# A change to a kernel

A Trainium2 kernel in raw Bass. Each change is traced through the code before it is run; then its result is given, and at the end why.

## The inputs

From the reference program:

~~~python
D_MODEL = 2048
BATCH = 1
SEQ = 256
DEPTH = 1
DEC_BATCH = 8
DEC_SEQ = 8
PAST_LEN = 256
PAGE_SIZE = 128
F32 = jnp.float32
N_META = 16
RMS_EPS = 1e-6
M_H = 4
M_DK = 128
M_DV = 256
M_CHUNK = 64
F_BIAS_INIT = 3.0
A_H = 8
A_DH = 128
IDX_H = 16
IDX_D = 64
TOPK_MAX = 256
Q_BLOCK = 128
REL_BUCKETS = 32
REL_MAX_DIST = 128
PEER_H = 8
PEER_DQ = 256
N_KEYS = 128
N_EXPERTS = N_KEYS * N_KEYS
PEER_TOPK = 16
PEER_BLOCK = 128
IN_SPLITS = (M_H * M_DK, M_H * M_DK, M_H * M_DV, M_H * M_DV, M_H, M_H,
             A_H * A_DH, A_H * A_DH, A_H * A_DH, IDX_H * IDX_D, IDX_D, IDX_H)
P_IN = sum(IN_SPLITS)
MIX = M_H * M_DV + A_H * A_DH
kernel_name = 'mlstm_dsa_peer_hybrid_step'
_drawn_inputs = setup_inputs
def setup_inputs(seed: int = 0) -> dict:
    key = jax.random.key(seed)
    ks = jax.random.split(key, 24)
    n_pages = PAST_LEN // PAGE_SIZE
    n_used = DEC_BATCH * n_pages
    n_pool = n_used + max(1, n_used // 4)
    def nrm(k, shape, s):
        return jax.random.normal(k, shape, F32) * s
    page_table = jax.random.permutation(ks[8], n_pool)[:n_used].reshape(DEC_BATCH, n_pages).astype(jnp.int32)
    return {
        'x_prompt': nrm(ks[0], (BATCH, SEQ, D_MODEL), 1.0),
        'x_sample': nrm(ks[1], (DEC_BATCH, DEC_SEQ, D_MODEL), 1.0),
        'cache_k': nrm(ks[2], (DEPTH, n_pool, PAGE_SIZE, A_H, A_DH), 1.0),
        'cache_v': nrm(ks[3], (DEPTH, n_pool, PAGE_SIZE, A_H, A_DH), 1.0),
        'cache_kidx': nrm(ks[4], (DEPTH, n_pool, PAGE_SIZE, IDX_D), 1.0),
        'state_C': nrm(ks[5], (DEPTH, DEC_BATCH, M_H, M_DK, M_DV), 0.1),
        'state_n': nrm(ks[6], (DEPTH, DEC_BATCH, M_H, M_DK), 0.1),
        'state_m': nrm(ks[7], (DEPTH, DEC_BATCH, M_H), 1.0),
        'page_table': page_table,
        'meta_tokens': nrm(ks[9], (N_META, D_MODEL), 1.0),
        'rel_bias': nrm(ks[10], (REL_BUCKETS, A_H), 0.5),
        'final_norm_g': 1.0 + nrm(ks[11], (D_MODEL,), 0.02),
        'norm1_g': 1.0 + nrm(ks[12], (DEPTH, D_MODEL), 0.02),
        'w_in': nrm(ks[13], (DEPTH, D_MODEL, P_IN), D_MODEL ** -0.5),
        'b_i': nrm(ks[14], (DEPTH, M_H), 0.1),
        'b_f': F_BIAS_INIT + nrm(ks[15], (DEPTH, M_H), 0.1),
        'mh_norm_g': 1.0 + nrm(ks[16], (DEPTH, M_H * M_DV), 0.02),
        'w_out': nrm(ks[17], (DEPTH, MIX, D_MODEL), MIX ** -0.5),
        'norm2_g': 1.0 + nrm(ks[18], (DEPTH, D_MODEL), 0.02),
        'peer_wq': nrm(ks[19], (DEPTH, D_MODEL, PEER_H * PEER_DQ), D_MODEL ** -0.5),
        'peer_k1': nrm(ks[20], (DEPTH, PEER_H, N_KEYS, PEER_DQ // 2), (PEER_DQ // 2) ** -0.5),
        'peer_k2': nrm(ks[21], (DEPTH, PEER_H, N_KEYS, PEER_DQ // 2), (PEER_DQ // 2) ** -0.5),
        'peer_u': nrm(ks[22], (DEPTH, N_EXPERTS, D_MODEL), D_MODEL ** -0.5),
        'peer_v': nrm(ks[23], (DEPTH, N_EXPERTS, D_MODEL), PEER_H ** -0.5),
    }
def setup_inputs(seed=0):
    import zlib
    import numpy as np
    out = dict(_drawn_inputs(seed))
    spreads = {}
    factors = {'final_norm_g': 8.423, 'b_f': 8.0, 'mh_norm_g': 3.107, 'norm2_g': 3.274}
    for name, (base, spread) in spreads.items():
        noise = np.random.default_rng([zlib.crc32(name.encode()), seed]).standard_normal(out[name].shape)
        drawn = base * np.exp(spread * noise) if base else spread * noise
        out[name] = __import__('jax').numpy.asarray(drawn.astype(out[name].dtype))
    for name, factor in factors.items():
        out[name] = (out[name] * factor).astype(out[name].dtype)
    return out
~~~

## The kernel

This version passes the check below. Parts that the changes do not touch are left out, as marked.

~~~python
from contextlib import ExitStack
import numpy as np
import concourse.bass as bass
from concourse import mybir
ALU = mybir.AluOpType
ACT = mybir.ActivationFunctionType
F32 = mybir.dt.float32
I32 = mybir.dt.int32
U32 = mybir.dt.uint32
FR = mybir.dt.float32r
AX_X = mybir.AxisListType.X
P = 128
D = 2048
KC = D // P
META, SEQ, SB, ST = 16, 256, 8, 8
TP = META + SEQ
TS = SB * ST
T = TP + TS
N = SEQ + TS
MH, DK, DV = 4, 128, 256
AH, DH = 8, 128
IH, ID = 16, 64
# ... lines 23 to 25 left out
KS = PAST + ST
# ... lines 27 to 35 left out
C_IG, C_FG = 3072, 3076
C_AQ, C_AK, C_AV, C_IQ, C_IK, C_IW = 3080, 4104, 5128, 6152, 7176, 7240
J_MQ, J_MK, J_MV, J_MO, J_AQ, J_AK, J_AV, J_IQ = 0, 4, 8, 16, 24, 32, 40, 48
NJ = 56
TILES = NJ + 2
# ... lines 41 to 50 left out
BTW = 400
RW = 528
# ... lines 53 to 56 left out
SEEN = (META + P, TP)
SINCE = (0, 112, 240)
SCORE_AT = (0, 256, 400, 416)
SAMPLE_ORDER = (0, 4, 1, 5, 2, 6, 3, 7)
SAMPLE_BANK = {0: 0, 1: 0, 4: 1, 5: 1, 2: 2, 3: 2, 6: 3, 7: 3}
HD = 1024
HSTEPS = 6
# ... lines 64 to 71 stand in the diff
    nf = np.maximum(rel, 1).astype(np.float32)
    scale = np.float32(np.log(128 / half))
    large = half + (np.log(nf / np.float32(half)).astype(np.float32) / scale * np.float32(BUCKETS - half)).astype(np.int32)
    return np.where(rel < half, rel, np.minimum(large, BUCKETS - 1))
def constants():
    p = np.arange(P)
    out = {}
    out["ident"] = np.eye(P)
    out["ones"] = np.ones((P, P))
    out["iota"] = np.tile(np.arange(P), (P, 1))
    s = np.arange(TP)
    out["causal_p"] = np.stack([np.where(s[None] <= META + 128 * i + p[:, None], 0, NEG) for i in range(2)], 1).reshape(P, -1)
    t = META + np.arange(SEQ)
    out["decay_p"] = np.stack([np.where(c + p[:, None] <= t[None], 0, NEG) for c, _ in NAT[:3]], 1).reshape(P, -1)
    r = np.arange(TS)
    same = r[:, None] // ST == r[None] // ST
    out["decay_s"] = np.where(same & (r[:, None] <= r[None]), 0, NEG)
# ... lines 89 to 95 stand in the diff
    out["pick_b"] = out["pick_b"].reshape(TS, -1)
    out["flip"] = np.eye(P)[::-1]
    out["flip_t"] = np.kron(np.eye(AH), np.eye(ST)[::-1])
    out["bucket_hot"] = np.arange(BUCKETS)[:, None] == bucket_of(271 - np.arange(RW))[None]
    at, packed, col = {}, [], 0
    for name, a in out.items():
        at[name] = (col, a.shape)
        packed.append(np.pad(a.astype(np.float32), ((0, P - a.shape[0]), (0, 0))))
        col += a.shape[1]
    return at, np.concatenate(packed, 1)
def plan_jobs():
# ... lines 107 to 116 left out
    early += [(("wcol",), 4)] + [(("ix", *divmod(k, IH)), 4 + (k + 1) % 4) for k in range(2 * IH)]
# ... lines 118 to 151 left out
def build(nc, a, o, consts, const_at):
# ... lines 153 to 155 left out
    def at(name, offset, shape, dt=F32):
        return nc.alloc_sbuf_tensor_at(name, shape, dt, offset=base + offset, align_bytes=4)
    def sem(name):
        return ctx.enter_context(nc.semaphore(name))
# ... lines 160 to 187 left out
    def tail_sync(sp, out, load_values):
# ... lines 189 to 209 left out
        def broadcast(dst, src, done):
            sp.dma_start(dst[:], bass.AP(tensor=src.tensor, offset=src.offset, ap=[[0, P], [1, D]])).then_inc(S[done], 16)
# ... lines 212 to 389 left out
    def weight_high(act, n):
# ... lines 391 to 393 left out
        nc.scalar.copy(wfh[n % NH][:], raw_row(n)[:]).then_inc(S["wk_hi"], 1)
# ... lines 395 to 397 left out
    def tail_scalar(act, link):
# ... lines 399 to 411 left out
        def one_gelu(r):
# ... lines 413 to 423 left out
            if r not in APART:
# ... lines 425 to 428 left out
                src = ident if t < 2 else ident2[:]
                nc.scalar.activation(diag[n % ND][:, 0:COLS[t]], src, ACT.Copy, scale=dot).then_inc(S["diag_done"], 1)
# ... lines 431 to 437 left out
        def project(g, beside):
# ... lines 439 to 470 left out
            for t in tiles:
                for q in range(4):
                    if g:
                        evacuate(("xt", t, q), x2T[t][:, 4 * q:4 * q + 4, :])
                    else:
                        b = take(act, ("xt", 0, q))
                        nc.scalar.copy(lh[:, 4 * q:4 * q + 4, :], b[:].rearrange("p (n w) -> p n w", n=4)).then_inc(S["lhs_hi"], 1)
# ... lines 478 to 537 left out
    def tail_vector(dve, link):
# ... lines 539 to 551 left out
        def head_step(t, h, u):
# ... lines 553 to 569 left out
            else:
                key_of(1)
                nc.vector.scalar_tensor_tensor(expert[t][:, PK * h:PK * h + PK], slot[:, 0, :], float(NK), slot[:, 1, :], ALU.mult, ALU.add).then_inc(S["e_done"], 1)
# ... lines 573 to 575 left out
        def halves():
# ... lines 577 to 579 left out
            for n in range(2):
                half = slice(TS * n, TS * n + TS)
# ... lines 582 to 584 left out
        def row_mean(t):
# ... lines 586 to 588 left out
            nc.vector.tensor_scalar(ssq[0:w, 0:1], yst[0:w, 0:1], 1.0 / D, EPS, ALU.mult, ALU.add).then_inc(S["sums_ms"], 1)
        def row_out(t):
# ... lines 591 to 594 left out
            for d in range(4):
                part = slice(512 * d, 512 * d + 512)
                ins = nc.vector.scalar_tensor_tensor(h1[t][0:w, part], accs[t][d][0:w, :], yst[0:w, 1:2], gf[0:w, part], ALU.mult, ALU.mult)
                if t == 2 or d == 3:
                    ins.then_inc(S["y_done"], 1)
        def one_dot(r):
# ... lines 601 to 603 left out
            nc.vector.tensor_tensor_reduce(u, u, x2n[t][:], 1.0, 0.0, ALU.mult, ALU.add, dots[t % 2][:, j:j + 1]).then_inc(S["dot_done"], 1)
        def apart(r):
# ... lines 606 to 609 left out
            nc.vector.scalar_tensor_tensor(h1[0][:], rows_in[r % NG][:, D:2 * D], dots[0][:, r:r + 1], h1[0][:], ALU.mult, ALU.add).then_inc(S["apart_done"], 1)
# ... lines 611 to 706 left out
    with ctx:
# ... lines 708 to 712 left out
        small = 7232
        PR = 29696
        CH = T * 4
        projT = at("projT", PR, [P, NJ, T])
        xnat = at("xnat", PR, [P, 3, D])
        WR = PR + NJ * CH
        wring = [at(f"wring{s}", WR + s * 16384, [P, KC, LD]) for s in range(2)]
# ... lines 720 to 722 left out
        NR = WR + 33024 + KC * CH
# ... lines 724 to 727 left out
        xnh = at("xnh", NR + 512, [P, KC, T], FR)
        xnl = at("xnl", WR + 33024, [P, KC, T], FR)
# ... lines 730 to 735 left out
            return c1[0:shape[0], c - NC0:c - NC0 + shape[1]]
        rows = 20992
        mrow = at("mrow", rows, [MH, T])
        rrow = at("rrow", rows + CH, [MH, T])
# ... lines 740 to 746 stand in the diff
        bcum = at("bcum", LATE + 2 * CH, [MH, T])
        li = at("li", LATE + 3 * CH, [MH, T])
        bhot = at("bhot", LATE + 5376, [BUCKETS, RW])
        brow = at("brow", LATE + 7488, [AH, RW])
        bt_raw = at("bt_raw", LATE + 9600, [P, AH, BTW])
        ikT = at("ikT", NR + 38400, [P, T])
# ... lines 753 to 757 left out
        wcol = at("wcol", 3968, [P, 2, IH])
# ... lines 759 to 764 left out
        bi = at("bi", small, [MH, 1])
        bf = at("bf", small + 4, [MH, 1])
        m0 = at("m0", small + 8, [MH, SB])
        pages = at("pages", small + 40, [1, SB * 2], I32)
        nrow = at("nrow", small + 104, [SB * MH, P])
        relb = at("relb", small + 616, [BUCKETS, AH])
        npr = at("npr", small + 648, [P, MH])
        nsa = at("nsa", small + 664, [P, SB * MH])
# ... lines 773 to 853 left out
        bank = [ctx.enter_context(nc.psum_tensor(f"bank{i}", [P, 512], F32)) for i in range(8)]
        accs = [bank[4:8], bank[0:4], bank[4:8]]
        rb_dram = nc.dram_tensor("rb_dram", (AH, RW), F32).ap()
        bank_free = [sem(f"bank_free{i}") for i in range(8)]
        mm_ready = sem("mm_ready")
        S = {n: sem(n) for n in (
            "const_in", "ki_sent", "v_sent", "m_sent", "small_in", "x_in0", "x_in1", "x_in2", "g1_in", "mean_done", "rms_done",
            "gate_rows", "bhot_in", "bt_in", "act_step", "vec_step", "square", "square_used",
            "rnorm_sqrt", "rnorm_done", "xn_done", "xnh_done", "xnl_done", "w_hi", "w_lo", "w_in0", "w_in1",
            "proj_mm", "proj_lo", "proj_hi", "gates", "gates_ln", "rows_done", "rows_exp",
# ... lines 864 to 874 left out
        def take(eng, key):
            eng.wait_ge(mm_ready, JOB[key] + 1)
            return bank[HOME[key]]
        def give(ins, key):
            return ins.then_inc(bank_free[HOME[key]], 1)
        def evacuated(eng, key):
            eng.wait_ge(bank_free[HOME[key]], TURN[key] + 1)
        def banks_idle(eng, key, which=range(8)):
            for b in which:
                n = sum(1 for k in JOB if HOME[k] == b and JOB[k] <= JOB[key])
# ... lines 885 to 895 stand in the diff
        block = ctx.enter_context(nc.Block())
        outs_sent = [0]
        @block.sync
        def _(sp):
            def out(dst, src):
                outs_sent[0] += 1
# ... lines 902 to 910 stand in the diff
                    dst, src = wring[b % 2][:], a["w_in"][0].rearrange("(k p) n -> p k n", p=P)[:, :, col:col + LD]
                sp.dma_start(dst, src).then_inc(S[f"w_in{b % 2}"], 16)
            sp.dma_start(c0[:], consts[:, 0:NC0]).then_inc(S["const_in"], 16)
            xp, xs, mt = a["x_prompt"][0], a["x_sample"].rearrange("b t d -> (b t) d"), a["meta_tokens"]
            sp.dma_start(xnat[0:META, 0, :], mt).then_inc(S["x_in0"], 16)
            sp.dma_start(xnat[META:P, 0, :], xp[0:P - META]).then_inc(S["x_in0"], 16)
            g = a["norm1_g"][0]
            sp.dma_start(g1[:], bass.AP(tensor=g.tensor, offset=g.offset, ap=[[0, P], [1, D]])).then_inc(S["g1_in"], 16)
            sp.dma_start(xnat[:, 1, :], xp[P - META:2 * P - META]).then_inc(S["x_in1"], 16)
            sp.dma_start(xnat[0:META, 2, :], xp[2 * P - META:SEQ]).then_inc(S["x_in2"], 16)
            sp.dma_start(xnat[META:META + TS, 2, :], xs).then_inc(S["x_in2"], 16)
# ... lines 922 to 927 left out
            sp.dma_start(bi[:], a["b_i"].rearrange("a h -> h a")).then_inc(S["small_in"], 16)
            sp.dma_start(bf[:], a["b_f"].rearrange("a h -> h a")).then_inc(S["small_in"], 16)
# ... lines 930 to 942 left out
            src = bass.AP(tensor=rb_dram.tensor, offset=rb_dram.offset, ap=[[1, P], [RW, AH], [1, BTW]])
            sp.dma_start(bt_raw[:], src).then_inc(S["bt_in"], 16)
            for h in range(AH):
                src = bass.AP(tensor=rb_dram.tensor, offset=rb_dram.offset + RW * h + 8, ap=[[1, ST], [1, KS]])
                sp.dma_start(bs_raw[ST * h:ST * h + ST], src).then_inc(S["bt_in"], 16)
# ... lines 948 to 965 left out
            def rows_out(name, i, c=None):
                c0_, w_ = NAT[i]
                if i < 3:
                    dst = o[f"{name}_prompt"][0, 0]
                    dst = dst.rearrange("t h d -> t (h d)") if name != "kidx" else dst
                    dst = dst[c0_:c0_ + w_]
                else:
                    dst = o[f"{name}_sample"][0].rearrange("b t h d -> (b t) (h d)") if name != "kidx" \
                        else o[f"{name}_sample"][0].rearrange("b t d -> (b t) d")
                if c is not None:
                    dst = dst[:, c:c + 512]
# ... lines 977 to 1000 left out
            sp.dma_start(o["m_prompt"][0].rearrange("a h -> h a"), mrow[:, TP - 1:TP], allow_slow_non_contiguous=True).then_inc(S["m_sent"], 16)
            sp.dma_start(o["m_sample"][0].rearrange("b h -> h b"),
                         mrow[:, TP:T].rearrange("h (b t) -> h b t", t=ST)[:, :, ST - 1], allow_slow_non_contiguous=True).then_inc(S["m_sent"], 16)
# ... lines 1004 to 1029 left out
        def _(pe):
            def open_bank(key):
                if TURN[key]:
                    pe.wait_ge(bank_free[HOME[key]], TURN[key])
                return bank[HOME[key]]
            def close(mm):
                mm.then_inc(mm_ready, 1)
            def flip(out_, in_, rows):
                return pe.transpose(out_, in_, ident[0:rows, 0:rows])
            def index_step(i, h):
                e = ID * (h % 2)
                t0 = META + P * i
                b = open_bank(("ix", i, h))
                close(pe.matmul(b[:, 0:SEEN[i]], projT[e:e + ID, J_IQ + h // 2, t0:t0 + P], ikT[e:e + ID, 0:SEEN[i]], start=True, stop=True))
            def weight_tile(n):
                w, t0 = tile_width(n), tile_tokens(n)
# ... lines 1046 to 1053 stand in the diff
                    pe.wait_ge(S["gate_rows"], 1)
                for k in range(KC):
                    pe.matmul(dst_, hi[:, k, :], xnh[:, k, t0:T], start=(k == 0), stop=False)
                    pe.matmul(dst_, hi[:, k, :], xnl[:, k, t0:T], start=False, stop=False)
                    mm = pe.matmul(dst_, lo[:, k, :], xnh[:, k, t0:T], start=False, stop=(k == KC - 1))
                mm.then_inc(S["proj_mm"], 1)
            def head_rows(h):
# ... lines 1061 to 1065 left out
                pe.matmul(b[:, 0:N], sel, rrow[:, META:T], start=True, stop=True)
                close(pe.matmul(b[:, N:N + TS], sel, wrow[:, TP:T], start=True, stop=True))
                b = open_bank(("mS", h))
                for j in range(3):
                    c, w = NAT[j]
                    pe.matmul(b[0:w, SCORE_AT[j]:SCORE_AT[j] + SEQ - SINCE[j]], projT[:, J_MK + h, c:c + w], projT[:, J_MQ + h, META + SINCE[j]:TP], start=True, stop=True)
                close(pe.matmul(b[0:TS, SCORE_AT[3]:SCORE_AT[3] + TS], projT[:, J_MK + h, TP:T], projT[:, J_MQ + h, TP:T], start=True, stop=True))
                for f in range(2):
                    b = open_bank(("nV", h, f))
                    for j, (c, w) in enumerate(NAT):
                        mm = flip(b[0:w, j * P:(j + 1) * P], projT[:, J_MV + 2 * h + f, c:c + w], P)
# ... lines 1077 to 1112 left out
            def head_turns(h):
# ... lines 1114 to 1120 left out
                for i in range(2):
                    evacuated(pe, ("mN", h, i))
                    for c in range(2):
                        mm = flip(b[:, (2 * c + i) * P:(2 * c + i + 1) * P], hnorm[i][:, c * P:(c + 1) * P], P)
# ... lines 1125 to 1127 left out
                for c in range(2):
                    flip(b[:, c * TS:(c + 1) * TS], hnormS[:, c * P:(c + 1) * P], TS)
# ... lines 1130 to 1132 left out
            for i, (_, w) in enumerate(XTILES):
                pe.wait_ge(S["xn_done"], i + 1)
                for q in range(4):
                    b = open_bank(("x", i, q))
                    for c in range(4):
                        mm = flip(b[:, c * w:(c + 1) * w], xnat[0:w, i, (4 * q + c) * P:(4 * q + c + 1) * P], w)
                    close(mm)
# ... lines 1140 to 1146 stand in the diff
                        close(pe.matmul(open_bank(("bt", h))[:, 0:BTW], const("flip"), bt_raw[:, h, :], start=True, stop=True))
                if n == HEAD_FIRST - 2:
                    b = open_bank(("cols",))
                    pe.wait_ge(S["rows_done"], 1)
                    pe.wait_ge(S["rows_exp"], 1)
                    for j, (c, w) in enumerate(NAT):
                        mm = flip(b[0:w, MH * j:MH * j + MH], crow[:, c:c + w], MH)
                    for j, (c, w) in enumerate(NTILES):
                        mm = flip(b[0:w, 16 + MH * j:16 + MH * j + MH], erow[:, META + c:META + c + w], MH)
                    close(mm)
                    close(flip(open_bank(("n0",))[:, 0:SB * MH], nrow[:], SB * MH))
                    pe.wait_ge(S["head_zero"], 1)
                if HEAD_FIRST <= n < HEAD_FIRST + 4 * MH:
                    (head_rows, head_sums, head_states, head_turns)[(n - HEAD_FIRST) % 4]((n - HEAD_FIRST) // 4)
# ... lines 1161 to 1167 stand in the diff
                        index_step(*divmod(k, IH))
                weight_tile(n)
                if n == 1:
                    b = open_bank(("gcols",))
                    pe.wait_ge(S["small_in"], 16 * SMALL_LOADS)
                    close(flip(b[:, 0:56], grow[:], 56))
# ... lines 1174 to 1177 left out
            for n in range(TILES - 4, TILES):
# ... lines 1179 to 1181 left out
            for i, (c, w) in enumerate(NAT):
                mm = flip(b[0:w, ID * i:ID * i + ID], ikT[0:ID, c:c + w], ID)
            close(mm)
            for i, (c, w) in enumerate(NAT):
                for q, j in ((2, J_AV), (3, J_AV + 4), (4, J_AK), (5, J_AK + 4)):
                    b = open_bank(("nat", i, q))
                    for n in range(4):
                        mm = flip(b[0:w, n * P:(n + 1) * P], projT[:, j + n, c:c + w], P)
# ... lines 1190 to 1255 left out
            for q in range(SB + 2):
# ... lines 1257 to 1276 left out
                if q == SB:
                    b = open_bank(("sQ",))
                    close(flip(b[0:TS, 0:AH * ST], newS[:], AH * ST))
# ... lines 1280 to 1284 left out
            tail_tensor(pe, open_bank, close, flip)
        @block.scalar
        def _(act):
# ... lines 1288 to 1298 left out
            def token_high(i):
                c, w = XTILES[i]
                for q in range(4):
                    b = take(act, ("x", i, q))
# ... lines 1303 to 1320 stand in the diff
            def index_relu(i, h):
                k = i * IH + h
                if k >= 3:
                    act.wait_ge(S["relu_used"], k - 2)
                b = take(act, ("ix", i, h))
                give(nc.scalar.activation(relu[k % 3][:, 0:SEEN[i]], b[:, 0:SEEN[i]], ACT.Relu), ("ix", i, h))
            def head_decay(h):
                for f in range(2):
                    b = take(act, ("nV", h, f))
                    nc.scalar.copy(mv_nat[:, 0:2, P * f:P * f + P], b[:, 0:2 * P].rearrange("p (j e) -> p j e", j=2))
                    nc.scalar.copy(mv_nat[0:META, 2, P * f:P * f + P], b[0:META, 2 * P:3 * P])
                    give(nc.scalar.copy(mv_nat[0:TS, 3, P * f:P * f + P], b[0:TS, 3 * P:4 * P]), ("nV", h, f))
# ... lines 1333 to 1338 left out
                nc.scalar.mul(dlast[:], gated[:, :, SEQ - 1], scale_k).then_inc(S["decay_done"], 1)
                act.wait_ge(S["decay_raw"], 2 * h + 2)
                nc.scalar.activation(decayS[:], decayS[:], ACT.Exp).then_inc(S["decay_done"], 1)
            def head_squares(h):
                b = take(act, ("nK", h))
                nc.scalar.mul(mk_nat[:], b[0:TS, 3 * P:4 * P], scale_k).then_inc(S["mk_copied"], 1)
# ... lines 1345 to 1351 left out
                b = bank[HOME["nK", h]]
# ... lines 1353 to 1356 left out
                give(ins, ("nK", h))
# ... lines 1358 to 1360 left out
            nc.scalar.activation(rms1[:, 5:6], ident[:, 0:1], ACT.Sqrt)
            row_square(0)
            row_square(1)
            token_high(0)
# ... lines 1365 to 1374 stand in the diff
                        index_relu(*divmod(k, IH))
                if n == 4:
                    act.wait_ge(S["gates"], 1)
                    link(nc.scalar.activation(tmp[:], tmp[:], ACT.Exp, scale=-1.0))
                    nc.scalar.activation(tmp[:], tmp[:], ACT.Ln, bias=1.0).then_inc(S["gates_ln"], 1)
                elif n == 9:
                    act.wait_ge(S["rows_done"], 1)
                    nc.scalar.activation(erow[:], mrow[:], ACT.Exp, scale=-1.0)
                    nc.scalar.activation(wrow[:, TP:T], wrow[:, TP:T], ACT.Exp).then_inc(S["rows_exp"], 1)
                elif HEAD_FIRST < n <= HEAD_FIRST + 4 * MH and (n - HEAD_FIRST) % 4 == 1:
# ... lines 1385 to 1387 left out
                elif HEAD_FIRST < n <= HEAD_FIRST + 4 * MH and (n - HEAD_FIRST) % 4 == 2:
                    head_squares((n - HEAD_FIRST - 2) // 4)
                elif n == 38:
                    name, count = evacuated_by(2 + SLOTS.index(J_MO + 7))
                    act.wait_ge(S[name], count)
                    link(nc.scalar.activation(projT[:, J_MO:J_MO + 8, META:T], projT[:, J_MO:J_MO + 8, META:T], ACT.Sigmoid))
            b = take(act, ("natki",))
            for i, (_, w) in enumerate(NAT):
                ins = nc.scalar.copy(nki[0:w, i, :], b[0:w, ID * i:ID * i + ID])
            give(ins, ("natki",))
            for i, (_, w) in enumerate(NAT):
                for q in (4, 5):
                    b = take(act, ("nat", i, q))
                    give(nc.scalar.copy(natk[2 * i + q % 2][0:w, :], b[0:w, :]), ("nat", i, q))
# ... lines 1402 to 1425 left out
            nc.scalar.copy(lh[:], mixA[:]).then_inc(S["lhs_hi"], 1)
            for q in range(SB + 1):
# ... lines 1428 to 1431 left out
                if q:
# ... lines 1433 to 1436 left out
                    give(nc.scalar.copy(pz[:, 0:2, :, TS - ST:TS], b[:, 0:2 * AH * ST].rearrange("p (n h t) -> p n h t", n=2, h=AH)), ("sP", n))
# ... lines 1438 to 1440 left out
            give(nc.scalar.copy(outS[:], b[:]), ("sO",))
            weight_high(act, 2)
            b = take(act, ("sT2",))
            give(nc.scalar.copy(mixC[:, AH:2 * AH, :], b[:].rearrange("p (h t) -> p h t", h=AH)), ("sT2",))
            tail_scalar(act, link)
        @block.gpsimd
        def _(pool):
# ... lines 1448 to 1456 left out
            for h in range(MH):
                pool.wait_ge(S["decay_done"], 2 * h + 2)
                pool.wait_ge(S["mk_copied"], h + 1)
# ... lines 1460 to 1466 stand in the diff
            for n in range(2):
                rows_ = slice(ID * n, ID * n + ID)
                for c in range(IH // 2):
                    ins = nc.gpsimd.tensor_copy(iqz[rows_, :, (2 * c + n) * ST:(2 * c + n + 1) * ST],
                                                projT[rows_, J_IQ + c, TP:T].rearrange("p (b t) -> p b t", t=ST))
# ... lines 1472 to 1480 left out
            nc.gpsimd.tensor_copy(kiT[:, :, PAST:KS], ikT[:, TP:T].rearrange("p (b t) -> p b t", t=ST)).then_inc(S["iqz_done"], 1)
# ... lines 1482 to 1492 left out
        def _(dve):
# ... lines 1494 to 1498 left out
            def row_scale(i):
# ... lines 1500 to 1502 left out
                nc.vector.tensor_scalar(r, r, 1.0 / D, EPS, ALU.mult, ALU.add).then_inc(S["mean_done"], 1)
# ... lines 1504 to 1507 left out
            def token_low(i):
                c, w = XTILES[i]
                for q in range(4):
                    b = take(dve, ("x", i, q))
                    dve.wait_ge(S["xnh_done"], 4 * i + q + 1)
                    give(nc.vector.tensor_tensor(xnl[:, 4 * q:4 * q + 4, c:c + w], b[:, 0:4 * w].rearrange("p (n w) -> p n w", n=4),
# ... lines 1514 to 1532 stand in the diff
            def scans(spans):
                for c, w, start in spans:
                    nc.vector.tensor_tensor_scan(bcum[:, c:c + w], lf[:, c:c + w], tmp[:, c:c + w], 0.0, ALU.add, ALU.add)
                    ins = nc.vector.tensor_tensor_scan(mrow[:, c:c + w], lf[:, c:c + w], li[:, c:c + w], start, ALU.add, ALU.max)
                link(ins)
            def gate_rows():
                link(nc.vector.tensor_tensor(rrow[:], bcum[:], mrow[:], ALU.subtract))
                nc.vector.tensor_tensor(crow[:], li[:], bcum[:], ALU.subtract)
                nc.vector.tensor_tensor(wrow[:, TP:T].rearrange("h (b t) -> h b t", t=ST), rrow[:, TP:T].rearrange("h (b t) -> h b t", t=ST),
                                        m0[:].rearrange("h (b a) -> h b a", a=1).to_broadcast([MH, SB, ST]), ALU.add).then_inc(S["rows_done"], 1)
            def index_sum(i, h):
                evacuated(dve, ("ix", i, h))
                k = i * IH + h
                w = SEEN[i]
                if h == 0:
                    ins = nc.vector.tensor_scalar(keep[i][:, 0:w], relu[k % 3][:, 0:w], wcol[:, i, 0:1], None, ALU.mult)
                else:
                    ins = nc.vector.scalar_tensor_tensor(keep[i][:, 0:w], relu[k % 3][:, 0:w], wcol[:, i, h:h + 1], keep[i][:, 0:w], ALU.mult, ALU.add)
                ins.then_inc(S["relu_used"], 1)
                dve.wait_ge(S["relu_used"], k + 1)
            def best_eight(i, n):
                causal = const("causal_p")[:, i * TP:i * TP + SEEN[i]]
                scores = keep[i][:, 0:SEEN[i]]
                if n == 0:
                    link(nc.vector.tensor_tensor(scores, scores, causal, ALU.add))
# ... lines 1558 to 1563 left out
            def head_decay(h):
                b = take(dve, ("mR", h))
                for j in range(3):
                    w = NAT[j][1]
                    since = SINCE[j]
                    ins = nc.vector.scalar_tensor_tensor(gated[0:w, j, since:SEQ], b[0:w, since:SEQ], ccol[0:w, j, h:h + 1],
                                                         mask[0:w, j * SEQ + since:(j + 1) * SEQ], ALU.add, ALU.add)
                ins.then_inc(S["decay_raw"], 1)
                nc.vector.scalar_tensor_tensor(decayS[:], b[0:TS, SEQ:N], ccol[0:TS, 3, h:h + 1], const("decay_s"), ALU.add, ALU.add).then_inc(S["decay_raw"], 1)
# ... lines 1573 to 1584 left out
            def head_norm(h):
# ... lines 1586 to 1590 left out
                nc.vector.scalar_tensor_tensor(hst[:, 3:6], hst[:, 3:6], 1.0 / DV, hst[:, 6:9], ALU.mult, ALU.add).then_inc(S["var"], 1)
                dve.wait_ge(S["rms"], h + 1)
                link(nc.vector.reciprocal(hst[:, 9:12], hst[:, 3:6]))
                for i in range(2):
                    give(nc.vector.tensor_scalar(hnorm[i][:], b[i][:, 0:DV], hst[:, 9 + i:10 + i], None, ALU.mult), ("mN", h, i))
                give(nc.vector.tensor_scalar(hnormS[:], b[2][0:TS, 0:DV], hst[0:TS, 11:12], None, ALU.mult), ("sN", h))
            def head_states(h):
                for g, pair in enumerate(((0, 1), (4, 5), (2, 3), (6, 7))):
                    b = take(dve, ("sC", h, g))
                    for q in pair:
                        ins = nc.vector.scalar_tensor_tensor(C0[:, q, 0:DV], C0[:, q, 0:DV], abc[:, q:q + 1], b[:, DV * (q % 2):DV * (q % 2) + DV], ALU.mult, ALU.add)
                    give(ins, ("sC", h, g))
            def head_turns(h):
# ... lines 1604 to 1607 left out
                give(nc.vector.tensor_copy(cout[:], b[:, 0:DV]), ("mC", h))
                b = take(dve, ("mT", h))
                give(nc.vector.tensor_copy(projT[:, J_MV + 2 * h:J_MV + 2 * h + 2, META:TP], b[:].rearrange("p (c t) -> p c t", c=2)), ("mT", h))
                b = take(dve, ("sT", h))
                state_n = nsa[:].rearrange("p (b h) -> p b h", b=SB)[:, :, h]
                nc.vector.tensor_copy(projT[:, J_MV + 2 * h:J_MV + 2 * h + 2, TP:T], b[:, 0:2 * TS].rearrange("p (c t) -> p c t", c=2))
                link(nc.vector.tensor_tensor(state_n, n0[:, :, h], abc[:], ALU.mult))
                give(nc.vector.tensor_tensor(state_n, state_n, b[:, 2 * TS:2 * TS + SB], ALU.add), ("sT", h))
            row_scale(0)
            row_scale(1)
            token_low(0)
# ... lines 1619 to 1628 stand in the diff
                    give(nc.vector.tensor_copy(gcol[:], b[:, 0:56]), ("gcols",))
                    for c in range(2):
                        b = take(dve, ("bias", c))
                        give(nc.vector.tensor_copy(brow[:, c * (RW // 2):(c + 1) * (RW // 2)], b[0:AH, 0:RW // 2]), ("bias", c))
                elif n == 3:
                    gate_inputs()
                elif n == 5:
                    dve.wait_ge(S["gates_ln"], 1)
                    link(nc.vector.scalar_tensor_tensor(lf[:], mrow[:], 0.0, tmp[:], ALU.min, ALU.subtract))
                    link(nc.vector.memset(tmp[:], 0.0))
                    scans([(0, TP, 0.0)])
                elif n == 6:
                    scans([(TP + ST * q, ST, m0[:, q:q + 1]) for q in range(SB)])
                elif n == 7:
                    gate_rows()
                elif 10 < n <= 10 + AH // 2:
                    for h in (2 * (n - 11), 2 * (n - 11) + 1):
                        b = take(dve, ("bt", h))
                        give(nc.vector.tensor_copy(bt[:, h, :], b[:, 0:BTW]), ("bt", h))
                elif 48 <= n < 56:
                    if n == 48:
                        dve.wait_ge(S["act_step"], 2)
                    slot_ = projT[:, J_MO + n - 48, META:T]
                    link(nc.vector.tensor_scalar(slot_, slot_, gcol[:, n:n + 1], None, ALU.mult))
                elif n == HEAD_FIRST - 1:
# ... lines 1654 to 1660 left out
                    give(ins, ("cols",))
                    b = take(dve, ("n0",))
                    give(nc.vector.tensor_copy(n0[:], b[:, 0:SB * MH].rearrange("p (b h) -> p b h", b=SB)), ("n0",))
                    for name in ("cols", "n0"):
                        evacuated(dve, (name,))
                    dve.wait_ge(S["head_zero"], 1)
                elif HEAD_FIRST < n <= HEAD_FIRST + 4 * MH:
# ... lines 1668 to 1674 stand in the diff
                        index_sum(*divmod(k, IH))
# ... lines 1676 to 1682 stand in the diff
            for i, (_, w) in enumerate(NAT):
                for q in (2, 3):
                    b = take(dve, ("nat", i, q))
                    give(nc.vector.tensor_copy(av_nat[0:w, i, (q - 2) * 512:(q - 1) * 512], b[0:w, :]), ("nat", i, q))
            b = take(dve, ("bs",))
            give(nc.vector.tensor_copy(biasS[:], b[0:AH * ST, 0:KS]), ("bs",))
# ... lines 1689 to 1693 left out
            give(nc.vector.tensor_copy(nout[:], b[0:SB * MH, P:2 * P]), ("nout",))
            for i in range(2):
                if i:
                    dve.wait_ge(S["iqz_zero"], 1)
                    b = take(dve, ("wrep",))
                    give(nc.vector.tensor_tensor(n_block(wz), b[:, 0:TS].rearrange("p (b t) -> p b t", t=ST),
# ... lines 1700 to 1729 left out
            nc.vector.tensor_tensor(keepS[:], keepS[:], const("causal_s"), ALU.add).then_inc(S["keepS_done"], 1)
# ... lines 1731 to 1750 left out
            for h in range(AH):
                ins = nc.vector.tensor_tensor(pzn[:, h, :].rearrange("p (n t) -> p n t", t=ST),
                                              b[0:TS, ST * h:ST * h + ST].rearrange("p (a t) -> p a t", a=1).to_broadcast([TS, SB, ST]),
                                              same8[:].rearrange("p (n a) -> p n a", a=1).to_broadcast([TS, SB, ST]), ALU.mult)
            give(ins, ("sQ",))
# ... lines 1756 to 1761 left out
OUTS = [("y_prompt", (1, SEQ, D)), ("y_sample", (SB, ST, D)),
        ("k_prompt", (1, 1, TP, AH, DH)), ("v_prompt", (1, 1, TP, AH, DH)), ("kidx_prompt", (1, 1, TP, ID)),
        ("C_prompt", (1, 1, MH, DK, DV)), ("n_prompt", (1, 1, MH, DK)), ("m_prompt", (1, 1, MH)),
        ("k_sample", (1, SB, ST, AH, DH)), ("v_sample", (1, SB, ST, AH, DH)), ("kidx_sample", (1, SB, ST, ID)),
        ("C_sample", (1, SB, MH, DK, DV)), ("n_sample", (1, SB, MH, DK)), ("m_sample", (1, SB, MH))]
def kernel(**inputs):
# ... lines 1768 to 1771 left out
    for name in INS:
        arrays[f"in_{name}"] = np.ascontiguousarray(inputs[name])
        if name in ("cache_k", "cache_kidx", "peer_k1", "peer_k2", "peer_u", "peer_v"):
            continue
        dt = mybir.dt.from_np(arrays[f"in_{name}"].dtype)
        a[name] = nc.dram_tensor(f"in_{name}", arrays[f"in_{name}"].shape, dt, kind="ExternalInput").ap()
    for name, shape in OUTS:
# ... lines 1779 to 1788 stand in the diff
    a["peer_uv"] = nc.dram_tensor("in_peer_uv", arrays["in_peer_uv"].shape, F32, kind="ExternalInput").ap()
    arrays["in_keys_t"] = np.ascontiguousarray(arrays.pop("in_cache_k")[0].transpose(0, 3, 2, 1))
    kidx = arrays.pop("in_cache_kidx")[0].transpose(0, 2, 1)
    arrays["in_kidx_t"] = np.ascontiguousarray(np.concatenate([kidx, kidx], 1))
    for name in ("keys_t", "kidx_t"):
        a[name] = nc.dram_tensor(f"in_{name}", arrays[f"in_{name}"].shape, F32, kind="ExternalInput").ap()
    keys = np.stack([arrays.pop("in_peer_k1")[0], arrays.pop("in_peer_k2")[0]], 1)
    arrays["in_keys"] = np.ascontiguousarray(keys.transpose(3, 0, 1, 2).reshape(P, 2 * PH * NK))
# ... lines 1797 to 1803 left out
~~~

## The check

Each version is built for the chip and then run in the instruction-level simulator with its race detector on. The run must end, and the outputs must be finite and agree with the reference within bounds. A version can fail by a data race, a semaphore race, a deadlock, NaN or inf, wrong values, a read of memory that it has not written, or a refusal by the build. The simulator fills memory that was never written with NaN and refuses most reads of bytes that still belong to an earlier tile. The race detector takes semaphore waits and drains, with what follows from them, as order. Queue order serves between TensorE's matmuls and transposes, except in the row-tile case below; on another engine it does not order a compute instruction's write after an earlier compute instruction's read, whatever the distance. It also counts as data races, when nothing orders them, two engines on one PSUM bank and 32-partition quadrant, reads included; two matmuls from different row tiles of one tiling mode into one bank and quadrant; and two Pool instructions in which different Q7 cores both read or both write the same 16 partitions, the cores being counted from each operand's start partition. A wait on an engine's compute instruction covers its earlier compute instructions. Most reads of SBUF or PSUM bytes last written under another tensor's name are refused, padding included.

## Change 1, to the kernel above

~~~diff
--- before.py
+++ after.py
@@ -64,8 +64,8 @@
 POINTS_B = 2 * KC + 3 + 4 + 2 * KC + 1 + 8
 LD = 256
 SMALL_LOADS = 11
-SM_W = (128, 80)
-SM = 208
+SM = 100
+IROWS = MH + IH
 def bucket_of(rel):
     rel = np.maximum(rel, 0)
     half = BUCKETS // 2
@@ -89,7 +89,7 @@
     ks = np.arange(KS)
     out["causal_s"] = np.where(ks[None] <= PAST + (r % ST)[:, None], 0, NEG)
     out["head_row"] = (np.arange(MH)[:, None, None] == np.arange(MH)[None, :, None]).repeat(P, 2).reshape(MH, -1)
-    out["spread_h"] = np.arange(IH)[:, None] == (p // ST)[None]
+    out["spread_h"] = np.arange(IROWS)[:, None] - MH == (p // ST)[None]
     out["same_t"] = (p % ST)[:, None] == np.tile(np.arange(ST), SB)[None]
     ht = np.arange(AH * ST)
     out["pick_b"] = ((r // ST)[:, None, None] == np.arange(SB)[None, :, None]) & ((r % ST)[:, None, None] == (ht % ST)[None, None])
@@ -740,7 +740,7 @@
         crow = at("crow", rows + 2 * CH, [MH, T])
         wrow = at("wrow", rows + 3 * CH, [MH, T])
         erow = at("erow", rows + 4 * CH, [MH, T])
-        iwT = at("iwT", rows + 5 * CH, [IH, T])
+        iwT = at("iwT", rows + 5 * CH, [IROWS, T])
         LATE = PR + 42112
         lf = at("lf", LATE, [MH, T])
         tmp = at("tmp", LATE + CH, [MH, T])
@@ -885,11 +885,11 @@
                 if n > 0:
                     eng.wait_ge(bank_free[b], n)
         def tile_width(n):
-            return SM_W[n] if n < 2 else P
+            return SM if n == 1 else P
         def tile_tokens(n):
             return META if n >= 2 and SLOTS[n - 2] in NO_META else 0
         def evacuated_by(n):
-            return ("proj_lo", 2 * (n // 4) + n % 4 + 1) if n % 4 < 2 else ("proj_hi", 2 * (n // 4) + n % 4 - 1)
+            return ("proj_lo", 2 * (n // 4) + n % 4) if n % 4 < 2 else ("proj_hi", 2 * (n // 4) + n % 4 - 1)
         scale_k = float(DK) ** -0.5
         scale_a = float(DH) ** -0.5
         scale_i = float(ID) ** -0.5 * float(IH) ** -0.5
@@ -902,9 +902,9 @@
                 sp.dma_start(dst, src).then_inc(S["out_sent"], 16)
             def load_block(b):
                 if b >= 2:
-                    sp.wait_ge(S["proj_mm"], 2 * (b - 1))
+                    sp.wait_ge(S["proj_mm"], 2 * b - 3)
                 if b == 0:
-                    dst, src = wring[0][:, :, 0:SM], a["w_small"].rearrange("(k p) n -> p k n", p=P)
+                    dst, src = wring[0][:, :, P:P + SM], a["w_small"].rearrange("(k p) n -> p k n", p=P)
                 else:
                     j = SLOTS[2 * (b - 1)]
                     col = C_MQ + P * j if j < J_AQ else C_AQ + P * (j - J_AQ)
@@ -1046,8 +1046,8 @@
                 dst_ = bank[n % 4][0:w, t0:T]
                 lo = wl[n // 2 % 2][:, :, P * (n % 2):P * (n % 2) + w]
                 hi = wh[n % 2][:, :, 0:w]
-                pe.wait_ge(S["w_lo"], n + 1)
-                if n >= 4:
+                pe.wait_ge(S["w_lo"], n)
+                if n > 4:
                     name, count = evacuated_by(n - 4)
                     pe.wait_ge(S[name], count)
                 if n == 5:
@@ -1140,7 +1140,7 @@
             for i in range(3):
                 for q in range(4):
                     evacuated(pe, ("x", i, q))
-            for n in range(TILES):
+            for n in range(1, TILES):
                 if 10 <= n < 10 + AH // 2:
                     pe.wait_ge(S["bt_in"], 16 * (1 + AH))
                     for h in (2 * (n - 10), 2 * (n - 10) + 1):
@@ -1161,7 +1161,7 @@
                 if n == IX_FIRST:
                     b = open_bank(("wcol",))
                     for i in range(2):
-                        mm = flip(b[:, IH * i:IH * i + IH], iwT[:, META + P * i:META + P * i + P], IH)
+                        mm = flip(b[:, IROWS * i:IROWS * i + IROWS], iwT[:, META + P * i:META + P * i + P], IROWS)
                     close(mm)
                 if IX_FIRST <= n < IX_FIRST + IH:
                     for k in (2 * (n - IX_FIRST), 2 * (n - IX_FIRST) + 1):
@@ -1303,18 +1303,18 @@
                     nc.scalar.copy(xnh[:, 4 * q:4 * q + 4, c:c + w], b[:, 0:4 * w].rearrange("p (n w) -> p n w", n=4)).then_inc(S["xnh_done"], 1)
             def high(n):
                 b, w = n // 2, tile_width(n)
-                if n % 2 == 0:
+                if n == 1 or n % 2 == 0:
                     act.wait_ge(S[f"w_in{b % 2}"], 16 * (b // 2 + 1))
-                if n >= 2:
-                    act.wait_ge(S["proj_mm"], n - 1)
+                if n > 2:
+                    act.wait_ge(S["proj_mm"], n - 2)
                 nc.scalar.copy(wh[n % 2][:, :, 0:w], wring[b % 2][:, :, P * (n % 2):P * (n % 2) + w]).then_inc(S["w_hi"], 1)
             def tile_out(n):
-                act.wait_ge(S["proj_mm"], n + 1)
+                act.wait_ge(S["proj_mm"], n)
                 t0 = tile_tokens(n)
-                if n == 0:
-                    ins = nc.scalar.copy(ikT[:], bank[0][:, 0:T])
-                elif n == 1:
-                    ins = nc.scalar.mul(iwT[:], bank[1][64:64 + IH, 0:T], scale_i)
+                if n == 1:
+                    for half in range(2):
+                        nc.scalar.copy(ikT[ID * half:ID * half + ID, :], bank[1][0:ID, 0:T])
+                    ins = nc.scalar.mul(iwT[:], bank[1][ID:ID + IROWS, 0:T], scale_i)
                 else:
                     ins = nc.scalar.copy(projT[:, SLOTS[n - 2], t0:T], bank[n % 4][:, t0:T])
                 ins.then_inc(S["proj_lo"], 1)
@@ -1365,10 +1365,10 @@
             row_square(2)
             token_high(1)
             token_high(2)
-            for n in range(TILES + 2):
+            for n in range(1, TILES + 2):
                 if n < TILES:
                     high(n)
-                if n >= 2 and (n - 2) % 4 < 2:
+                if n > 2 and (n - 2) % 4 < 2:
                     tile_out(n - 2)
                 if IX_FIRST < n <= IX_FIRST + IH:
                     for k in (2 * (n - 1 - IX_FIRST), 2 * (n - 1 - IX_FIRST) + 1):
@@ -1460,7 +1460,7 @@
                 keys_ = mk_nat[:].rearrange("p (a k) -> p a k", a=1).to_broadcast([TS, SB, DK])
                 ends = decayS[:].rearrange("p (b t) -> p b t", t=ST)[:, :, ST - 1:ST].to_broadcast([TS, SB, DK])
                 nc.gpsimd.tensor_tensor(kwz[:], keys_, ends, ALU.mult).then_inc(S["kwz_done"], 1)
-            pool.wait_ge(S["proj_mm"], TILES)
+            pool.wait_ge(S["proj_mm"], TILES - 1)
             nc.gpsimd.memset(wz[:], 0.0)
             nc.gpsimd.memset(iqz[:], 0.0).then_inc(S["iqz_zero"], 1)
             pool.wait_ge(S["iqz_zero"], 1)
@@ -1514,19 +1514,19 @@
                                                  xnh[:, 4 * q:4 * q + 4, c:c + w].bitcast(F32), ALU.subtract), ("x", i, q))
             def low(n):
                 w = tile_width(n)
-                dve.wait_ge(S["w_hi"], n + 1)
+                dve.wait_ge(S["w_hi"], n)
                 part = slice(P * (n % 2), P * (n % 2) + w)
                 ring = n // 2 % 2
                 nc.vector.tensor_tensor(wl[ring][:, :, part], wring[ring][:, :, part], wh[n % 2][:, :, 0:w].bitcast(F32), ALU.subtract).then_inc(S["w_lo"], 1)
             def tile_out(n):
-                dve.wait_ge(S["proj_mm"], n + 1)
+                dve.wait_ge(S["proj_mm"], n)
                 t0 = tile_tokens(n)
                 nc.vector.tensor_copy(projT[:, SLOTS[n - 2], t0:T], bank[n % 4][:, t0:T]).then_inc(S["proj_hi"], 1)
             def gate_inputs():
                 b = bank[1]
-                dve.wait_ge(S["proj_mm"], 2)
-                nc.vector.tensor_scalar(li[:], b[0:MH, 0:T], bi[:, 0:1], None, ALU.add)
-                nc.vector.tensor_scalar(mrow[:], b[32:32 + MH, 0:T], bf[:, 0:1], None, ALU.add).then_inc(S["gate_rows"], 1)
+                dve.wait_ge(S["proj_mm"], 1)
+                nc.vector.tensor_scalar(li[:], b[ID:ID + MH, 0:T], bi[:, 0:1], None, ALU.add)
+                nc.vector.tensor_scalar(mrow[:], b[96:96 + MH, 0:T], bf[:, 0:1], None, ALU.add).then_inc(S["gate_rows"], 1)
                 dve.wait_ge(S["gate_rows"], 1)
                 link(nc.vector.tensor_scalar(tmp[:], mrow[:], -1.0, None, ALU.mult))
                 nc.vector.tensor_tensor(tmp[:], tmp[:], mrow[:], ALU.max).then_inc(S["gates"], 1)
@@ -1619,10 +1619,10 @@
             row_scale(2)
             token_low(1)
             token_low(2)
-            for n in range(TILES + 2):
+            for n in range(1, TILES + 2):
                 if n < TILES:
                     low(n)
-                if n >= 2 and (n - 2) % 4 >= 2:
+                if n > 2 and (n - 2) % 4 >= 2:
                     tile_out(n - 2)
                 if n == 2:
                     b = take(dve, ("gcols",))
@@ -1668,7 +1668,7 @@
                     (head_decay, head_norm, head_states, head_turns)[(n - HEAD_FIRST - 1) % 4]((n - HEAD_FIRST - 1) // 4)
                 if n == IX_FIRST:
                     b = take(dve, ("wcol",))
-                    give(nc.vector.tensor_copy(wcol[:], b[:, 0:2 * IH].rearrange("p (i h) -> p i h", i=2)), ("wcol",))
+                    give(nc.vector.tensor_copy(wcol[:], b[:, 0:2 * IROWS].rearrange("p (i h) -> p i h", i=2)[:, :, MH:IROWS]), ("wcol",))
                     evacuated(dve, ("wcol",))
                 if IX_FIRST < n <= IX_FIRST + IH:
                     for k in (2 * (n - 1 - IX_FIRST), 2 * (n - 1 - IX_FIRST) + 1):
@@ -1676,7 +1676,7 @@
                 top = n - 1 - IX_FIRST - IH // 2
                 if 0 < top <= 2 * (TOPK_P // 8):
                     best_eight(*divmod(top - 1, TOPK_P // 8))
-            dve.wait_ge(S["proj_mm"], TILES)
+            dve.wait_ge(S["proj_mm"], TILES - 1)
             for c, w in NTILES:
                 nc.vector.tensor_tensor(mix[c // P][:, 0:AH, :], projT[:, J_MV:J_MV + AH, META + c:META + c + w],
                                         projT[:, J_MO:J_MO + AH, META + c:META + c + w], ALU.mult).then_inc(S["mix_done"], 1)
@@ -1779,10 +1779,10 @@
         o[name] = nc.dram_tensor(f"out_{name}", shape, F32, kind="ExternalOutput").ap()
     w = arrays["in_w_in"][0]
     small = np.zeros((D, SM), w.dtype)
-    small[:, 0:ID] = small[:, ID:2 * ID] = w[:, C_IK:C_IK + ID]
-    small[:, P:P + MH] = w[:, C_IG:C_IG + MH]
-    small[:, P + 32:P + 32 + MH] = w[:, C_FG:C_FG + MH]
-    small[:, P + 64:P + 64 + IH] = w[:, C_IW:C_IW + IH]
+    small[:, 0:ID] = w[:, C_IK:C_IK + ID]
+    small[:, ID:ID + MH] = w[:, C_IG:C_IG + MH]
+    small[:, ID + MH:ID + MH + IH] = w[:, C_IW:C_IW + IH]
+    small[:, 96:96 + MH] = w[:, C_FG:C_FG + MH]
     arrays["in_w_small"] = small
     a["w_small"] = nc.dram_tensor("in_w_small", small.shape, F32, kind="ExternalInput").ap()
     arrays["in_peer_uv"] = np.concatenate([arrays.pop("in_peer_u")[0], arrays.pop("in_peer_v")[0]], 1)
~~~

### Trace

1. The diff, hunk by hunk.
- Constants: `SM_W` goes, `SM` becomes 100, `IROWS = 20`.
- `spread_h`: 20 rows, shifted by `MH`.
- `iwT`: [20, T] instead of [16, T].
- `tile_width`, `evacuated_by`: tile 0 is gone; the `proj_lo` count drops by one.
- `load_block`: `proj_mm` wait `2b-3`; block 0 lands in `wring[0]` columns 128:228.
- `weight_tile`: `w_lo` wait `n`; evacuation wait from n > 4.
- The three tile loops start at 1.
- `("wcol",)` transposes: 20 columns each.
- ScalarE `high`, `tile_out`: counts shifted; tile 1 now makes two `ikT` copies and `iwT` from `bank[1]`.
- Pool and DVE final `proj_mm` waits: `TILES - 1`.
- DVE `low`, `tile_out`, `gate_inputs`: counts shifted; gate rows read from partitions 64 and 96 of `bank[1]`.
- `wcol` copy: slice `MH:IROWS`.
- Host: `small` repacked.

2. Layout of tile 1. Columns of `small` become partitions of `bank[1][0:100, 0:336]`: 0:64 ik, 64:68 input gate, 68:84 iw, 84:96 zero, 96:100 forget gate. `hi`, `lo` and `wring` use the slice `P * (n % 2)` = 128 to 228, which is where `load_block(0)` now writes. `high(1)` gains the `w_in0` wait for 16 through `n == 1`. Every partition read later (0:64, 64:84, 64:68, 96:100) is written by the matmul, and each operand starts at 0, 64 or 96.

3. Counters. After tile n completes, `proj_mm`, `w_hi` and `w_lo` each hold n.
- `low(1)` waits `w_hi >= 1`; `weight_tile(1)` waits `w_lo >= 1`; tile 57 waits 57. These match.
- `high(3)` overwrites `wh[1]` and waits `proj_mm >= 1` (tile 1); `high(2)` is the first user of `wh[0]`; `high(57)` waits 55.
- `load_block(2)` overwrites `wring[0]` and waits `proj_mm >= 1`, tile 1, which follows `low(1)` and `high(1)`. `load_block(3)` waits 3 (tiles 2, 3); `load_block(28)` waits 53, the second tile of block 26.
- `low(4)` overwrites `wl[0]` after `high(4)`, which waits `proj_mm >= 2`, covering tile 1.
- `TILES - 1` = 57 is the final value, so both final waits are reachable.

4. `evacuated_by`. ScalarE evacuates tiles 1, 4, 5, 8, 9, giving `proj_lo` 1, 2, 3, 4, 5. The formula gives 1, 2, 3, 4, 5 for these. `proj_hi` is unchanged: tiles 2, 3, 6, 7 give 1 to 4. Tile 4 is now the first weight tile in `bank[0]`; the removed wait was for tile 0's evacuation, and `evacuated(pe, ("x", i, q))` precedes the loop. Tile 5 waits `proj_lo >= 1` and `gate_rows >= 1` before reusing `bank[1]`. The increment on the `iwT` multiply covers the two earlier copies. No count is out of reach.

5. `iwT` and `wcol`. Rows 0:4 of `iwT` hold scaled input gates, rows 4:20 the index weights. The transposes fill columns 0:40 of the bank; the copy takes `[:, :, 4:20]` into `wcol` [128, 2, 16]. `spread_h` has zero rows 0:4 and maps row r to head r-4. Bytes per partition of `iwT` stay at `CH` = 1344. The use of `spread_h` in `("wrep",)` is in lines left out.

6. Who reads `bank[1]` after tile 1, and in which 32-partition quadrant? Before the change ScalarE read `bank[1][64:80]` (quadrant 2) and DVE read `b[0:4]` and `b[32:36]` (quadrants 0 and 1), so the engines never shared a quadrant. After it:
- ScalarE `tile_out(1)`: `bank[1][0:ID, 0:T]` twice (quadrants 0, 1), then `nc.scalar.mul(iwT[:], bank[1][ID:ID + IROWS, 0:T], scale_i)`, partitions 64:84, quadrant 2.
- DVE `gate_inputs`: `b[ID:ID + MH, 0:T]`, partitions 64:68, quadrant 2; then `b[96:96 + MH, 0:T]`, quadrant 3.
Both engines now read quadrant 2 of bank 1. The Trainium skill, page "PSUM — Partial Sum Buffer", states that a ScalarE read and a VectorE read on one bank and quadrant collide, and the check counts this pair as a race unless a wait orders it.

7. Is the `li` read ordered after the `iwT` multiply? ScalarE's queue: `high(1)`, `high(2)`, `high(3)`, `tile_out(1)` at n = 3, `high(4)`. DVE's queue at n = 3: `low(3)`, no `tile_out` since `(n - 2) % 4` = 1, then `gate_inputs()`.
- `low(3)` waits `w_hi >= 3`, raised by `high(3)`, which stands before `tile_out(1)`.
- `gate_inputs` waits `proj_mm >= 1`, raised by tile 1's last matmul; it says nothing of ScalarE's later reads.
- The n = 2 takes on `mm_ready` are for `("gcols",)` and `("bias", c)`. `("gcols",)` follows `weight_tile(1)`. The bias jobs are issued in lines left out.
- The first DVE wait covering `tile_out(1)` is `w_hi >= 4` in `low(4)`, after `gate_inputs`. No printed DVE line waits on `proj_lo` here.
This direction stays open.

8. Is the multiply ordered after the `li` read instead? `tile_out(1)` waits only `act.wait_ge(S["proj_mm"], n)` with n = 1; `high(3)` waits `proj_mm >= 1`. `gate_rows` is awaited by PE at tile 5 and by DVE itself. ScalarE's first wait that follows from `gate_inputs` is `act.wait_ge(S["gates"], 1)` at n = 4, after `tile_out(1)`. Neither direction has a wait, so the two reads of bank 1, quadrant 2 are unordered on every schedule.

9. Remaining places.
- The second `ikT` copy reads PSUM partitions 0:64 and writes SBUF 64:128. The Trainium skill does not say whether ScalarE accepts a 64-partition shift; both starts are quadrant-aligned. The two copies write disjoint halves.
- The matmul output has 100 partitions with float32r operands, against 80 before; no printed rule limits this, and the question stays with the build.
- The `mrow` read in quadrant 3 has no ScalarE partner.
- `wring[0]` columns 0:128 are no longer filled by block 0 and are not read until block 2 writes them.

10. Weighing. Counters, layout and slices agree with one another (steps 2 to 5), so a deadlock or wrong values are not expected. A build refusal of the shifted copy or the 100-row output would come first, but no cited rule supports it. The unordered pair of steps 6 to 8 is certain from the printed lines and is met early, right after tile 1. The forecast is a data race: ScalarE's `iwT` multiply and VectorE's `li` add both reading bank 1, partitions 64 to 95.

Verdict before the run: it fails with a data race (chance of passing: 4 in 100).

### Result

The version failed with a data race.

~~~text
PsumBankConflict: PSUM bank conflict (core 0): DVE READ(bank1) and the earlier Activation READ(bank1) both use PSUM bank 1, partitions 64-95, and nothing orders them: the earlier instruction is Activation instruction #25 and engine DVE is only synchronized with Activation instructions through #22.
Prior Instruction I-7793 : ACT Activation out=[dt.float32@iwT_75_set:[[336, 20], [1, 336]]] in=[dt.float32@bank1_set+32768:[[512, 20], [1, 336]], 0, 0.03125, 0] func=ActivationFunctionType.Identity  update:S[proj_lo]++1
Current Instruction I-12621 : DVE TensorScalarPtr wait:S[proj_mm]>=1 out=[dt.float32@li_79_set:[[336, 4], [1, 336]]] in=[dt.float32@bank1_set+32768:[[512, 4], [1, 336]], dt.float32@bi_96_set:[[1, 4], [1, 1]]] op0=AluOpType.add reverse0=False op1=AluOpType.bypass reverse1=False apply_transpose=False is_tensor_scalar_addr=False is_scalar_tensor_tensor=False is_tensor_tensor_scan=False negate_second_output=False 
~~~

## Trying a fix

Steps 6 to 8 found this. The earlier Activation #25 is the `iwT` multiply; DVE, synchronized only through #22, reads `li` from bank 1, partitions 64-95. A repair must make `gate_inputs` wait for `proj_lo` 1, which that multiply raises.

~~~diff
--- before.py
+++ after.py
@@ -1526,4 +1526,5 @@
                 b = bank[1]
                 dve.wait_ge(S["proj_mm"], 1)
+                dve.wait_ge(S["proj_lo"], 1)
                 nc.vector.tensor_scalar(li[:], b[ID:ID + MH, 0:T], bi[:, 0:1], None, ALU.add)
                 nc.vector.tensor_scalar(mrow[:], b[96:96 + MH, 0:T], bf[:, 0:1], None, ALU.add).then_inc(S["gate_rows"], 1)
~~~

The first `proj_lo` increment sits on the `iwT` multiply, so both DVE reads follow it; the next increment, tile 4's, comes later on the same engine. No cycle shows: before `tile_out(1)` ScalarE needs only loads, token work and tile 1, all supplied before `gate_inputs`. Tile 5 still waits for `proj_lo` and `gate_rows`. The remaining risk is a fault hidden by the stop: the shifted `ikT` copy or the left-out use of `spread_h`. Passing is likely. Chance of passing: 88 in 100.

The patched version passed the check.

The run confirms that the added wait on `proj_lo` orders the pair and that the check finds no other fault behind it; the patched version was not run on a chip. It cures the fault and gives up the overlap of VectorE's gate reads with ScalarE's reads of tile 1. The kept `proj_mm` wait is now implied. The "must" before the patch is false: `tile_out(1)` could wait for `gate_rows` instead. No other printed place needs mending. The claim that no cycle shows rested partly on left-out lines, such as those of `row_square`; the patched run ended, which bears it out.

## Why change 1 failed

The rule, from the check's statement and the Trainium skill page "PSUM — Partial Sum Buffer": two engines may not use one PSUM bank and 32-partition quadrant unordered, reads included.

Before the change both reads were equally unordered; different quadrants protected them.

On a chip the fault would show if the reads overlap in time: that skill page reports status 1004 and wrong read data for ScalarE-read with VectorE-read.

The trace in hindsight. Steps 6 to 8 decided it, naming the exact pair and quadrant. Step 2 is false in one detail: `hi` is `wh[n % 2][:, :, 0:w]`, columns 0:100 for tile 1, and only `lo` and `wring` use the slice 128 to 228; the verdict does not rest on it. The first sentence of step 3 holds for `proj_mm` only: `high(n + 1)` and `low(n + 1)` may run before tile n completes, so `w_hi` and `w_lo` then hold at least n; the waits checked there do not depend on it.

Step 7 left the `("bias", c)` jobs to left-out lines, so step 10's "certain from the printed lines" claimed too much; the message settles that doubt. Step 9 set the 100-partition output against 80 only, though tile 0 before the change and the later weight tiles have 128.

Step 5 left the `("wrep",)` use of `spread_h` unseen. The patched version adds one wait and keeps everything else, so the counters of steps 3 and 4, the `spread_h` shift, the `ikT` copy into partitions 64:128 and the 100-partition matmul build and pass together in the simulator.

To carry over. When a repack of matmul output columns moves rows to other PSUM partitions, list each engine's reads and writes of that bank by 32-partition quadrant, and where two engines now share one, look for waits that order one access after the other, directly or through another engine; a common wait on the matmul does not order them.
